# A change to a kernel

A Trainium2 kernel in Tile for eight cores. Each change is traced through the code before it is run; then its result is given, and at the end why.

## The reference

~~~python
import math
import jax, jax.numpy as jnp
from jax import lax
import numpy as np
D_MODEL = 1024
BATCH = 1
SEQ = 2048
DEPTH = 1
D_CONV = 512
CONV_K = 3
N_HEADS = 8
HEAD_DIM = 64
D_ATTN = N_HEADS * HEAD_DIM
N_IDX_HEADS = 8
IDX_DIM = 64
TOPK_MAX = 256
Q_BLOCK = 128
N_BUCKETS = 32
MAX_EXACT = 16
MAX_DISTANCE = 128
D_FF = -(-8 * D_MODEL // (3 * 256)) * 256
EPS = 1e-6
PROJ_SIZES = (
    D_CONV, D_CONV, D_CONV,
    D_ATTN, HEAD_DIM, HEAD_DIM,
    N_IDX_HEADS * IDX_DIM, IDX_DIM,
    N_IDX_HEADS,
    D_MODEL, D_MODEL,
)
N_PROJ = int(sum(PROJ_SIZES))
PROJ_SPLITS = [int(v) for v in np.cumsum(PROJ_SIZES)[:-1]]
kernel_name = "hybrid_shortconv_dsa_gated_block"
def rms_norm(x, g):
    xf = x.astype(jnp.float32)
    y = xf * lax.rsqrt(jnp.mean(xf * xf, axis=-1, keepdims=True) + EPS)
    return (y * g.astype(jnp.float32)).astype(x.dtype)
def rel_bucket(dist):
    n = jnp.maximum(dist, 0)
    large = MAX_EXACT + (jnp.log(jnp.maximum(n, 1).astype(jnp.float32) / MAX_EXACT)
                         / math.log(MAX_DISTANCE / MAX_EXACT)
                         * (N_BUCKETS - MAX_EXACT)).astype(jnp.int32)
    large = jnp.minimum(large, N_BUCKETS - 1)
    return jnp.where(n < MAX_EXACT, n, large)
def short_conv_mixer(gate_b, gate_c, x_a, conv_w):
    u = gate_c * x_a
    rhs = conv_w[:, None, :].astype(u.dtype)
    y = lax.conv_general_dilated(u, rhs, window_strides=(1,), padding=[(CONV_K - 1, 0)],
                                 dimension_numbers=("NWC", "WIO", "NWC"),
                                 feature_group_count=D_CONV)
    return gate_b * y
def dsa_attention(q, k, v, iq, ik, iw, rel_bias):
    bsz, seq_len = q.shape[0], q.shape[1]
    k_top = min(TOPK_MAX, seq_len // 4)
    n_blk = seq_len // Q_BLOCK
    iw = iw * (N_IDX_HEADS ** -0.5 * IDX_DIM ** -0.5)
    s_pos = jnp.arange(seq_len, dtype=jnp.int32)
    t_blocks = s_pos.reshape(n_blk, Q_BLOCK)
    def to_blocks(a):
        return jnp.moveaxis(a.reshape(bsz, n_blk, Q_BLOCK, *a.shape[2:]), 1, 0)
    gather = jax.vmap(lambda arr, ind: arr[ind])
    def block_fn(args):
        q_b, iq_b, iw_b, t_b = args
        dots = jnp.einsum("bthd,bsd->bths", iq_b, ik)
        score = jnp.einsum("bth,bths->bts", iw_b, jax.nn.relu(dots)).astype(jnp.float32)
        causal = s_pos[None, :] <= t_b[:, None]
        score = jnp.where(causal[None], score, -jnp.inf)
        _, idx = lax.top_k(score, k_top)
        valid = idx <= t_b[None, :, None]
        k_sel = gather(k, idx)
        v_sel = gather(v, idx)
        logits = jnp.einsum("bthd,btkd->bhtk", q_b, k_sel).astype(jnp.float32) * (HEAD_DIM ** -0.5)
        bias = rel_bias[rel_bucket(t_b[None, :, None] - idx)]
        logits = logits + jnp.moveaxis(bias, -1, 1).astype(jnp.float32)
        logits = jnp.where(valid[:, None], logits, -jnp.inf)
        p = jax.nn.softmax(logits, axis=-1).astype(v.dtype)
        o = jnp.einsum("bhtk,btkd->bthd", p, v_sel)
        return o.reshape(bsz, Q_BLOCK, D_ATTN)
    out = lax.map(block_fn, (to_blocks(q), to_blocks(iq), to_blocks(iw), t_blocks))
    return jnp.moveaxis(out, 0, 1).reshape(bsz, seq_len, D_ATTN)
def setup_float32(seed: int = 0) -> dict:
    key = jax.random.key(0)
    ks = jax.random.split(key, 16)
    f32 = jnp.float32
    nrm = lambda k, shape, scale: jax.random.normal(k, shape, f32) * scale
    return {
        "x": nrm(ks[0], (BATCH, SEQ, D_MODEL), 1.0),
        "g_mix": 1.0 + nrm(ks[1], (DEPTH, D_MODEL), 0.02),
        "w_in": nrm(ks[2], (DEPTH, D_MODEL, N_PROJ), D_MODEL ** -0.5),
        "b_gate": nrm(ks[3], (DEPTH, 2 * D_MODEL), 0.02),
        "conv_w": nrm(ks[4], (DEPTH, CONV_K, D_CONV), CONV_K ** -0.5),
        "w_branch_a": nrm(ks[5], (DEPTH, D_CONV, D_MODEL), D_CONV ** -0.5),
        "w_branch_b": nrm(ks[6], (DEPTH, D_ATTN, D_MODEL), D_ATTN ** -0.5),
        "w_out": nrm(ks[7], (DEPTH, D_MODEL, D_MODEL), D_MODEL ** -0.5),
        "rel_bias": nrm(ks[8], (N_BUCKETS, N_HEADS), 0.5),
        "g_ffn": 1.0 + nrm(ks[9], (DEPTH, D_MODEL), 0.02),
        "w_ffn_gate": nrm(ks[10], (DEPTH, D_MODEL, D_FF), D_MODEL ** -0.5),
        "w_ffn_up": nrm(ks[11], (DEPTH, D_MODEL, D_FF), D_MODEL ** -0.5),
        "w_ffn_down": nrm(ks[12], (DEPTH, D_FF, D_MODEL), D_FF ** -0.5),
        "g_final": 1.0 + nrm(ks[13], (D_MODEL,), 0.02),
    }
def reference_float32(x, g_mix, w_in, b_gate, conv_w, w_branch_a, w_branch_b, w_out, rel_bias,
              g_ffn, w_ffn_gate, w_ffn_up, w_ffn_down, g_final):
    bsz, seq_len, _ = x.shape
    for layer in range(DEPTH):
        h = rms_norm(x, g_mix[layer])
        proj = h @ w_in[layer]
        (c_b, c_c, c_x, q, k, v, iq, ik, iw, g_a, g_b) = jnp.split(proj, PROJ_SPLITS, axis=-1)
        y_a = short_conv_mixer(c_b, c_c, c_x, conv_w[layer]) @ w_branch_a[layer]
        attn = dsa_attention(q.reshape(bsz, seq_len, N_HEADS, HEAD_DIM), k, v,
                             iq.reshape(bsz, seq_len, N_IDX_HEADS, IDX_DIM), ik, iw, rel_bias)
        y_b = attn @ w_branch_b[layer]
        gates = jax.nn.sigmoid(jnp.concatenate([g_a, g_b], axis=-1) + b_gate[layer])
        merged = gates[..., :D_MODEL] * y_a + gates[..., D_MODEL:] * y_b
        x = x + merged @ w_out[layer]
        h2 = rms_norm(x, g_ffn[layer])
        x = x + (jax.nn.silu(h2 @ w_ffn_gate[layer]) * (h2 @ w_ffn_up[layer])) @ w_ffn_down[layer]
    return rms_norm(x, g_final)
_drawn_inputs = setup_float32
def setup_float32(seed=0):
    import zlib
    import numpy as np
    out = dict(_drawn_inputs(seed))
    spreads = {}
    factors = {'b_gate': 8.0, 'rel_bias': 3.096, 'g_ffn': 4.255, 'g_final': 2.743}
    for name, (base, spread) in spreads.items():
        noise = np.random.default_rng([zlib.crc32(name.encode()), seed]).standard_normal(out[name].shape)
        drawn = base * np.exp(spread * noise) if base else spread * noise
        out[name] = __import__('jax').numpy.asarray(drawn.astype(out[name].dtype))
    for name, factor in factors.items():
        out[name] = (out[name] * factor).astype(out[name].dtype)
    return out
def setup_inputs():
    return {k: jnp.asarray(v).astype(jnp.bfloat16) for k, v in setup_float32(0).items()}
def reference(**inputs):
    out = reference_float32(**{k: v.astype(jnp.float32) for k, v in inputs.items()})
    return jax.tree.map(lambda v: v.astype(jnp.bfloat16), out)
~~~

## The kernel

This version passes the check below. Parts that the changes do not touch are left out, as marked.

~~~python
import math
from contextlib import ExitStack
import numpy as np
import ml_dtypes
import concourse.bass as bass
from concourse import mybir
from concourse.libnrt import PhysicalAddress, get_dma_mask_from_physical, logical_to_physical_core_id
BF = mybir.dt.bfloat16
F32 = mybir.dt.float32
F16 = mybir.dt.float16
ALU = mybir.AluOpType
AF = mybir.ActivationFunctionType
AX = mybir.AxisListType
S, D, H, DFF, TOPK = 2048, 1024, 8, 2816, 256
NFB = DFF // 128
EPS = 1e-6
BIG = 1e30
N_ITER = (9, 10)
SAFE = 60.0
GROUPS = [list(range(8))]
def input_shard_spec():
    return {}
def _bucket(n):
    n = np.maximum(n, 0)
    with np.errstate(divide="ignore"):
        large = 16 + (
            np.log(np.maximum(n, 1).astype(np.float32) / np.float32(16))
            / np.float32(math.log(8.0))
            * np.float32(16)
        ).astype(np.int32)
    return np.where(n < 16, n, np.minimum(large, 31))
# ... lines 32 to 60 left out
    def phys(r):
        return logical_to_physical_core_id(arm.logical - arm.logical % 8 + r, arm.node_id_4 & 1, trn_type="TRN2")
# ... lines 63 to 74 left out
def kernel(tc, ins, outs):
    nc = tc.nc
    V, A, G, PE, SP = nc.vector, nc.scalar, nc.gpsimd, nc.tensor, nc.sync
# ... lines 78 to 91 left out
    ET = mybir.EngineType
    with ExitStack() as st:
# ... lines 94 to 101 left out
        def cst(shape, dt, name, **kw):
            return const.tile(shape, dt, name=name, **kw)
        def at(shape, dt, name, **kw):
            return att.tile(shape, dt, name=name, **kw)
        def small(name, n=1):
            return const.tile([128, n], F32, name=name)
        def pacc(shape=(128, 512), dt=F32):
            return acc.tile(list(shape), dt, name="acc", tag="acc")
        def pbig():
            return big.tile([128, 1024], F32, name="big", tag="big")
        def wload(src, c, n, after=None, late=False):
            if late:
                t = ffp.tile([128, c, n], BF, name="wf", tag="wf", bufs=4)
            else:
                t = wp.tile([128, c, n], BF, name="w", tag="w")
            d = SP.dma_start(out=t[:], in_=src)
            if after is not None:
                tc.add_manual_dep(d.ins, after.ins.name, mybir.DependencyInfo(mybir.DependencyClass.Sync, mybir.DependencyReason.DATA), reason="send first")
            return t
# ... lines 121 to 142 left out
        A.dma_start(out=grow[:], in_=ins["g_mix"][0:1, :])
        A.dma_start(out=ctab[:], in_=id_d[:, :])
        SP.dma_start(out=xh[0:2, :], in_=x[bass.ds((pid * 16 + 2046) % 2048, 2), :])
        A.dma_start(out=xh[2:32, :], in_=xb[bass.ds((pid * 16 + 126) // 128, 15), bass.ds((pid * 16 + 126) % 128, 2), :])
        for lo, hi in ((640, 712), (0, 128), (128, 640)):
            SP.dma_start(out=w_kvi[:, :, lo:hi], in_=w_in[:, :, 2048 + lo : 2048 + hi])
        w_q = wload(w_in[:, :, 1536:2048], 8, 512)
        SP.dma_start(out=tok[1][:], in_=tok_d[bass.ds(pid * 256 + 128, 128), :])
# ... lines 151 to 162 left out
        def warmup(n):
            for _ in range(n):
                ps = pacc()
                PE.matmul(ps[:], warm[:, 0:128], warm[:], start=True, stop=True)
        warmup(8)
        V.memset(mhalf[:], -0.5)
        V.memset(phalf[:], 0.5)
        V.memset(ones[:], 1.0)
        G.iota(iota8[:], pattern=[[1, 8]], base=0, channel_multiplier=0, allow_small_or_imprecise_dtypes=True)
        vw = at([128, 16, 65], BF, "vw")
        V.memset(vw[:, :, 64:65], 1.0)
        wsum = at([128, 2, 1152], BF, "wsum")
        G.memset(wsum[:], 0.0)
        iota = at([128, 1024], F16, "iota", tag="T5")
        G.iota(iota[:], pattern=[[1, 1024]], base=0, channel_multiplier=0, allow_small_or_imprecise_dtypes=True)
        past, tri = at([128, 1024], BF, "past"), at([128, 1024], BF, "tri")
        def rms(src, gb, dst, p, tag, sq="A", halves=1):
            ss, rs = small(f"ss{tag}"), small(f"rs{tag}")
            if sq == "A":
                A.activation(dst, src, AF.Square, accum_out=ss[:p, :])
            else:
                V.scalar_tensor_tensor(dst, src, 1.0, src, ALU.mult, ALU.mult, accum_out=ss[:p, :])
            V.tensor_scalar(ss[:p, :], ss[:p, :], 1.0 / D, EPS, ALU.mult, ALU.add)
            G.tensor_tensor(rs[:p, :], ss[:p, :], mhalf[:p, :], ALU.pow)
            def scale(k):
                n = D // halves
                sl = slice(n * k, n * k + n)
                V.scalar_tensor_tensor(dst[:, sl], src[:, sl], rs[:p, :], gb[:p, sl], ALU.mult, ALU.mult)
# ... lines 191 to 195 left out
        def transposed(src, dst, copies, idle=0):
            for k in range(2):
                tp = pacc([128, 4, 128], BF)
                for c in range(4):
                    PE.transpose(tp[:, c, :], src[:, 512 * k + 128 * c : 512 * k + 128 * c + 128], ident)
                warmup(idle)
                copies[k](dst[:, 4 * k : 4 * k + 4], tp[:].rearrange("p c (g t) -> p c g t", t=16) if len(dst.shape) == 4 else tp[:])
        every = at([64, 8, 3, 256], BF, "every", tag="T0")
        cc_cm = tc.collective(replica_groups=GROUPS, shared_outs=[every[:]], sems=1)
        cc = cc_cm.__enter__()
        gmix = pbig()
        for k in range(2):
            PE.matmul(gmix[:, 512 * k : 512 * k + 512], ones1, grow[:, 512 * k : 512 * k + 512], start=True, stop=True)
        warmup(6)
        pm0, pm0b, pm1, rm = small("pm0"), small("pm0b"), small("pm1"), small("rm", 2)
        sq = at([128, 512], BF, "sq", tag="on1")
        A.activation(hs[0][:, 0:512], xs[0][:, 0:512], AF.Square, scale=1 / 32, accum_out=pm0[:])
        V.scalar_tensor_tensor(sq[:], xs[0][:, 512:D], 1.0 / D, xs[0][:, 512:D], ALU.mult, ALU.mult, accum_out=pm0b[:])
        A.activation(hs[1][:], xs[1][:], AF.Square, scale=1 / 32, accum_out=pm1[:])
        V.tensor_scalar(pm0[:], pm0[:], pm0b[:], EPS, ALU.add, ALU.add)
        G.tensor_tensor(rm[:, 0:1], pm0[:], mhalf[:], ALU.pow)
        def scaled(s, k):
            sl = slice(512 * k, 512 * k + 512)
            V.scalar_tensor_tensor(hs[s][:, sl], xs[s][:, sl], rm[:, s : s + 1], gmix[:, sl], ALU.mult, ALU.mult)
        scaled(0, 0)
        V.tensor_scalar(pm1[:], pm1[:], EPS, None, ALU.add)
        G.tensor_tensor(rm[:, 1:2], pm1[:], mhalf[:], ALU.pow)
        scaled(0, 1), scaled(1, 0), scaled(1, 1)
        transposed(hs[0], hTg[:, :, 0:8, 2:18], (A.copy, A.copy), 2)
        transposed(hs[1], hTg[:, :, 8:16, 2:18], (A.copy, V.tensor_copy), 1)
        sch = rms(xh[:], gmix, hh[:], 32, "mh")
        def mm_cols(ps, wt, lo, n, halo=False):
            if not halo:
                ps = ps.rearrange("n (g t) -> n g t", t=16)
            for c in range(8):
                PE.matmul(ps, wt[:, c, lo : lo + n], hT[:, c, :] if halo else hTg[:, c, :, 2:18], start=c == 0, stop=c == 7)
        mine = at([64, 3, 256], BF, "mine")
        iwT = at([8, 256], BF, "iwT")
        ps = pacc([72, 256])
        mm_cols(ps[:], w_kvi, 640, 72)
        A.copy(mine[:, 1, :], ps[0:64, :])
        V.tensor_copy(iwT[:], ps[64:72, :])
        ps = pacc([128, 256])
        mm_cols(ps[:], w_kvi, 0, 128)
        A.copy(mine[:, 0, :], ps[0:64, :])
        last = V.tensor_copy(mine[:, 2, :], ps[64:128, :])
        sch(0)
        cc.remote_dma_broadcast_einops(
            every[:].rearrange("p r i t -> p r (i t)"), mine[:].rearrange("p i t -> p (i t)"),
            remote_sem=cc.sems[0], repeat="R p f -> S p R f")
        cc.wait_inc(cc.sems[0], 16, acquire=[every[:]])
        cc_cm.__exit__(None, None, None)
        w_g = [wload(w_in[:, :, 2760:3272], 8, 512, after=last)]
        w_cx = wload(w_in[:, :, 1024:1536], 8, 512)
        w_cc = wload(w_in[:, :, 512:1024], 8, 512)
        w_cb = wload(w_in[:, :, 0:512], 8, 512)
        w_g += [wload(w_in[:, :, 2760 + 512 * i : 3272 + 512 * i], 8, 512) for i in range(1, 4)]
        SP.dma_start(out=gffn[:], in_=ins["g_ffn"][0].partition_broadcast(128))
        w_a = wload(wa_d, 4, 1024)
        w_b = wload(wb_d, 4, 1024)
        w_o = [wload(wo_d[:, :, 512 * i : 512 * i + 512], 8, 512) for i in range(2)]
        iqG = at([64, 16, 8, 16], BF, "iqG")
        qT = at([128, 4, 256], BF, "qT")
        rdiff = cst([128, 8], F32, "rdiff")
        rhi = cst([128, 8], BF, "rhi")
        for b in range(4):
            ps = pacc([128, 256])
            mm_cols(ps[:], w_kvi, 128 + 128 * b, 128)
            for par in range(2):
                (V.tensor_copy if par else A.copy)(iqG[:, :, 2 * b + par, :], ps[64 * par : 64 * par + 64, :].rearrange("p (g t) -> p g t", t=16))
        tp = pacc([128, 8, 32], BF)
        for c in range(8):
            PE.transpose(tp[:, c, :], hh[:, 128 * c : 128 * c + 128], ctab[0:32, 0:32])
        V.tensor_copy(hTg[:, :, :, 0:2], tp[:].rearrange("p c (g t) -> p c g t", t=2))
        ps = pacc([128, 2, 8, 16])
        PE.matmul(ps[:].rearrange("p s g t -> p (s g t)"), headrow, iwT[:], start=True, stop=True)
        for s in range(2):
            V.tensor_tensor(wsum[:, s].rearrange("p (g x) -> p g x", x=144)[:, :, 0:16], ps[:, s], own16[:, None, :].broadcast_to([128, 8, 16]), ALU.mult)
        def q_unit(b):
            ps = pacc([128, 256])
            mm_cols(ps[:], w_q, 128 * b, 128)
            A.mul(qT[:, b, :], ps[:], 0.125)
        for b in range(3):
            q_unit(b)
        biasT = at([128, 2, 4, 32], BF, "biasT")
        def bias_unit():
            ps = pacc([128, 2, 4, 4, 8])
            for j in range(2):
                for g in range(4):
                    o = 128 * (1 - j) + 12 - 4 * g
                    PE.matmul(ps[:, j, g], oh[:, o : o + 128], bd[:].rearrange("p i h -> p (i h)"), start=j == 0 and g == 0, stop=True, skip_group_check=True)
            for par in range(2):
                for j in range(2):
                    V.tensor_copy(biasT[:, par, :, 16 * j : 16 * j + 16], ps[:, j].rearrange("p g i h -> p h (g i)")[:, par::2])
        pT = cst([128, 28], F32, "pT")
        pTh = cst([128, 16], F32, "pTh")
        yaT = cst([128, 4, 256], BF, "yaT")
        cv = {}
        def conv_part(b, k):
            halo = k < 2
            ps = pacc([128, 288 if halo else 256])
            mm_cols(ps[:], (w_cx, w_cc, w_cb)[k], 128 * b, 128, halo=halo)
            t = const.tile([128, 288], F32, name=f"cv{k}", tag=f"cv{k}", bufs=1 if k == 2 else 2)
            A.copy(t[:, : 288 if halo else 256], ps[:])
            cv[k] = t
            if k == 1:
                u = cv[0]
                uv = u[:].rearrange("p (g t) -> p g t", t=18)
                y = const.tile([128, 16, 16], F32, name="y", tag="y", bufs=1)
                cv["y"] = y
                G.tensor_tensor(u[:], u[:], t[:], ALU.mult)
                def tap(d):
                    return pT[:, 4 * d + b : 4 * d + b + 1, None].broadcast_to([128, 16, 16])
                G.tensor_tensor(y[:], uv[:, :, 0:16], tap(0), ALU.mult)
                tv = t[:, 0:256].rearrange("p (g t) -> p g t", t=16)
                for d in (1, 2):
                    G.tensor_tensor(tv, uv[:, :, d : 16 + d], tap(d), ALU.mult)
                    G.tensor_tensor(y[:], y[:], tv, ALU.add)
            if k == 2:
                G.tensor_tensor(yaT[:, b, :], t[:, 0:256], cv["y"][:].rearrange("p g t -> p (g t)"), ALU.mult)
        ev = every[:].rearrange("p r i (b t) -> p i b r t", t=16)
        wins = [at([128 - 64 * i, 2048], BF, f"win{i}") for i in range(2)]
        wv = at([64, 2048], BF, "wv", tag="T4")
        def spread(dst, lo, i, s, eng):
            o = dst[lo : lo + 64, 1024 * s : 1024 * s + 1024].rearrange("p (b r t) -> p b r t", r=8, t=16)
            eng(o, ev[:, i, 8 * s : 8 * s + 8])
        sqq = cst([128, 1024], BF, "sqq", tag="mt")
        sqk = cst([128, 2048], BF, "sqk", tag="xr0")
        bmax, nmax, lim, prod, flag = small("bmax"), small("nmax", 2), small("lim"), small("prod", 4), small("flag")
        nmb, okb = cst([128, 2], BF, "nmb"), cst([1, 1], BF, "okb")
        unsafe = cst([1, 1], mybir.dt.int32, "unsafe")
        def squares():
            G.tensor_tensor(sqq[:], qT[:].rearrange("p h t -> p (h t)"), qT[:].rearrange("p h t -> p (h t)"), ALU.mult)
            G.tensor_tensor(sqk[:], wins[0][:], wins[0][:], ALU.mult)
        def norms():
            ps = big.tile([128, 24], F32, name="big", tag="big")
            for c in range(24):
                src = sqq[:, 128 * c : 128 * c + 128] if c < 8 else sqk[:, 128 * c - 1024 : 128 * c - 896]
                PE.matmul(ps[:, c : c + 1], src, ones[:, 0:1], start=True, stop=True, skip_group_check=True)
            V.tensor_reduce(nmb[:, 0:1], ps[:, 0:8], AX.X, ALU.max)
            V.tensor_reduce(nmb[:, 1:2], ps[:, 8:24], AX.X, ALU.max)
        def bias_bound():
            bd2 = cst([128, 32, 8], F32, "bd2", tag="on")
            V.tensor_tensor(bd2[:], relb[:], r31[:, None, :].broadcast_to([128, 32, 8]), ALU.subtract)
            V.tensor_reduce(bmax[:], bd2[:].rearrange("p b h -> p (b h)"), AX.X, ALU.max, apply_absolute_value=True)
            V.tensor_scalar(lim[:], bmax[:], -1.0, SAFE, ALU.mult, ALU.add)
            V.tensor_scalar(lim[:], lim[:], 0.0, None, ALU.max)
            V.tensor_tensor(lim[:], lim[:], lim[:], ALU.mult)
        def safety():
            ps = big.tile([1, 2, 128], BF, name="big", tag="big")
            for k in range(2):
                PE.transpose(ps[:, k, :], nmb[:, k : k + 1], ident)
            yield
            V.tensor_reduce(prod[0:1, 0:2], ps[:], AX.X, ALU.max)
            V.scalar_tensor_tensor(prod[0:1, 2:3], prod[0:1, 0:1], 0.5, prod[0:1, 1:2], ALU.mult, ALU.mult)
            V.tensor_tensor(okb[:], prod[0:1, 2:3], lim[0:1, :], ALU.is_lt)
            yield
            pf = big.tile([128, 1], F32, name="big", tag="big")
            PE.matmul(pf[:], ones1, okb[:], start=True, stop=True)
            yield
            V.tensor_scalar(unsafe[:], okb[:], -1.0, 1.0, ALU.mult, ALU.add)
            V.tensor_copy(flag[:], pf[:])
            yield
        class Sl:
            pass
        sl = [Sl(), Sl()]
        for s in range(2):
            o = sl[s]
            o.W = 1024 * (s + 1)
            o.ng = o.W // 512
            o.raw = at([128, o.W], F32, f"raw{s}", tag=("T3", "T6")[s])
            o.st6 = at([128, o.ng, 6], F32, f"st6{s}")
            for n in ("mu", "e2", "sd", "nlo", "wd", "sa", "sb", "y", "ny", "nz", "dd", "hi", "chi", "thr"):
                setattr(o, n, small(f"{n}{s}"))
            o.mv, o.v8 = small(f"mv{s}", 2), small(f"v8{s}", 8)
            o.cn, o.c2 = small(f"cn{s}", N_ITER[s]), small(f"c2{s}", N_ITER[s])
        need = small("need")
        for o in sl:
            V.memset(o.y[:], 0.5)
            V.memset(o.ny[:], -0.5 + 2.0**-22)
        V.memset(need[:], sl[0].W - 2 * TOPK + 0.5)
        def scores(s, relu_dve, extra=None):
            o = sl[s]
            q = 2 * s
            items = [[(q, 7, 512, 0), (q, 6, 512, 512)], [(q, 5, 512, 0), (q, 4, 512, 512)],
                      [(q, 3, 512, 0), (q, 2, 384, 512), (q, 0, 128, 896)],
                      [(q, 1, 256, 0), (q + 1, 7, 512, 512), (q + 1, 5, 256, 256)],
                      [(q + 1, 6, 384, 0), (q + 1, 4, 128, 384)]]
            items += [[(q, g, 512, 0), (q, g - 1, 512, 512)] for q in range(2 * s) for g in (7, 5, 3, 1)]
            if s == 0:
                assert TOPK == 256
                items = items[:2] + [[(0, 3, 512, 0), (0, 2, 384, 512), (1, 4, 128, 896)], [(1, 7, 512, 0), (1, 5, 256, 512)], [(1, 6, 384, 0)]]
            n = len(items)
            lasts = {}
            for i, it in enumerate(items):
                for k, (q, g, w, at_) in enumerate(it):
                    lasts[q] = (i, k)
            rts, scs = {}, {}
            def dots(i):
                d = pbig()
                w_ = 0
                for q, g, w, a in items[i]:
                    PE.matmul(d[:, a : a + w], iqG[:, 8 * s + g].rearrange("p h t -> p (h t)"),
                              wins[1][0:64, 512 * q : 512 * q + w], start=True, stop=True, skip_group_check=True)
                    w_ = max(w_, a + w)
                r = att.tile([128, 1024], BF, name="r", tag="r", bufs=6)
                if relu_dve(i):
                    V.tensor_scalar(r[:, 0:w_], d[:, 0:w_], 0.0, None, ALU.max)
                else:
                    A.activation(r[:, 0:w_], d[:, 0:w_], AF.Relu)
                rts[i] = r
            def sums(i):
                r = rts.pop(i)
                done = []
                for k, (q, g, w, a) in enumerate(items[i]):
                    new = q not in scs
                    if new:
                        scs[q] = pacc()
                    last = lasts[q] == (i, k)
                    PE.matmul(scs[q][:, 0:w], wsum[:, s, 128 * g : 128 * g + 128], r[:, a : a + w], start=new, stop=last, skip_group_check=True)
                    if last:
                        done.append(q)
                if s:
                    for q in done:
                        stats(q)
                    ready.extend(done)
            def stats(q):
                z = 512 * (q - 2 * s)
                if z >= 0:
                    V.tensor_tensor(scs[q][:], scs[q][:], past[:, z : z + 512], ALU.mult)
                V.bn_stats(o.st6[:, q, :], scs[q][:])
            o.stats = stats
            def masked(g):
                sc = scs.pop(g)
                q = 512 * (g - o.ng + 2)
                r = o.raw[:, 512 * g : 512 * g + 512]
                A.copy(r, sc[:])
                if q >= 0:
                    G.tensor_tensor(r, r, tri[:, q : q + 512], ALU.add)
            ready, held = [], []
            for i in range(0, n, 2):
                dots(i)
                if i + 1 < n:
                    dots(i + 1)
                if i >= 2:
                    sums(i - 2), sums(i - 1)
                for g in held:
                    masked(g)
                held, ready[:] = list(ready), []
                if extra and i in extra:
                    extra[i]()
            for i in range((n - 1) // 2 * 2, n):
                sums(i)
            for g in held:
                masked(g)
            def fin():
                if s:
                    for g in list(scs):
                        masked(g)
                    return
                new_s16(0)
                for g in list(scs):
                    sc = scs.pop(g)
                    h = slice(512 * g, 512 * g + 512)
                    PE.matmul(sc[:], ident, tri[:, h], start=False, stop=True, skip_group_check=True)
                    A.activation(o.s16[:, h], sc[:], AF.Relu, bias=o.sb[:], scale=o.sa[:])
                    A.activation(o.raw[:, h], sc[:], AF.Identity, bias=o.nlo[:])
            return fin
        def bracket(s):
            o, tk = sl[s], tok[s]
            mv, mu, e2, sd = o.mv, o.mu, o.e2, o.sd
            V.bn_aggr(mv[:], o.st6[:].rearrange("p g s -> p (g s)"))
            V.tensor_scalar(mu[:], mv[:, 0:1], tk[:, 0:1], None, ALU.mult)
            V.scalar_tensor_tensor(e2[:], mv[:, 0:1], mv[:, 0:1], mv[:, 1:2], ALU.mult, ALU.add)
            V.tensor_tensor(sd[:], mu[:], mu[:], ALU.mult)
            V.scalar_tensor_tensor(e2[:], e2[:], tk[:, 0:1], sd[:], ALU.mult, ALU.subtract)
            V.tensor_scalar(e2[:], e2[:], 0.0, None, ALU.max)
# ... lines 473 to 475 left out
            def rest():
                V.scalar_tensor_tensor(o.nlo[:], sd[:], tk[:, 1:2], mu[:], ALU.mult, ALU.subtract)
                V.tensor_scalar(o.wd[:], o.wd[:], sd[:], tk[:, 4:5], ALU.mult, ALU.add)
                V.reciprocal(o.sa[:], o.wd[:])
                V.tensor_tensor(o.sb[:], o.nlo[:], o.sa[:], ALU.mult)
            return rest
        def new_s16(s):
            o = sl[s]
            o.s16 = at([128, o.W], F16, f"s16{s}", tag=("TL2", "TL1")[s])
            o.j = at([128, o.W], F16, f"j16{s}", tag=("T5", "T0")[s])
        def normalized():
            o, n = sl[1], 1024
            new_s16(1)
            A.activation(o.s16[:, 0:n], o.raw[:, 0:n], AF.Relu, bias=o.sb[:], scale=o.sa[:])
            V.tensor_scalar(o.raw[:, n:], o.raw[:, n:], o.nlo[:], 0.0, ALU.add, ALU.max)
            V.tensor_scalar(o.s16[:, n:], o.raw[:, n:], o.sa[:], None, ALU.mult)
        def clamped():
            o = sl[1]
            A.activation(o.raw[:, 0:1024], o.raw[:, 0:1024], AF.Relu, bias=o.nlo[:])
        def search(s, *its, mid=()):
            o = sl[s]
            mid = list(mid)
            for i in its:
                V.tensor_scalar(o.j[:], o.s16[:], o.y[:], 0.0, ALU.is_ge, ALU.add, accum_out=o.cn[:, i : i + 1])
                if mid and i == its[-1]:
                    mid.pop(0)()
                V.tensor_scalar(o.dd[:], o.cn[:, i : i + 1], float(TOPK), 0.5, ALU.is_ge, ALU.subtract)
                V.scalar_tensor_tensor(o.y[:], o.dd[:], 2.0 ** -(i + 1), o.y[:], ALU.mult, ALU.add)
        def search0(*its):
            o = sl[0]
            for i in its:
                y, z = ((o.ny, o.nz), (o.nz, o.ny))[i % 2]
                A.activation(o.j[:], o.s16[:], AF.Sign, bias=y[:], accum_out=o.cn[:, i : i + 1])
                A.activation(o.dd[:], o.cn[:, i : i + 1], AF.Sign, bias=need[:])
                A.activation(z[:], o.dd[:], AF.Identity, bias=y[:], scale=-(2.0 ** -(i + 2)))
        def to_dve(n):
            o = sl[0]
            V.tensor_scalar(o.y[:], (o.ny, o.nz)[n % 2][:], -1.0, None, ALU.mult)
            V.tensor_scalar(o.cn[:, 0:n], o.cn[:, 0:n], 0.5, float(o.W // 2), ALU.mult, ALU.add)
# ... lines 515 to 532 left out
        def flip_mask(s, q, eng):
            o = sl[s]
            if q == 0:
                o.mT = at([128, o.W // 128, 128], BF, f"mT{s}", tag=("T8", "T4")[s])
            ps = pacc([128, 8, 128], BF)
            for g in range(8):
                PE.transpose(ps[:, g, :], o.sel[:, 1024 * q + 128 * g : 1024 * q + 128 * g + 128], ident)
            eng(o.mT[:, 8 * q : 8 * q + 8, :], ps[:])
        gate = cst([128, 16, 256], BF, "gate")
        mg = cst([128, 8, 256], BF, "mg")
        def gate_unit(b):
            ps = pacc([128, 256])
            mm_cols(ps[:], w_g[b // 4], 128 * (b % 4), 128)
            A.activation(gate[:, b, :], ps[:], AF.Tanh, bias=pTh[:, b : b + 1], scale=0.5)
        def a_unit(b):
            ps = pacc([128, 2, 256])
            for e in range(2):
                for c in range(4):
                    PE.matmul(ps[:, e, :], w_a[:, c, 128 * (b + e) : 128 * (b + e) + 128], yaT[:, c, :], start=c == 0, stop=c == 3)
            V.scalar_tensor_tensor(gate[:, b : b + 2, :], gate[:, b : b + 2, :], 1.0, ps[:], ALU.add, ALU.mult)
# ... lines 553 to 558 left out
        def fill(n, keep=0):
            for _ in range(min(n, len(units) - keep)):
                units.pop(0)()
        attnT = cst([128, 4, 256], BF, "attnT")
        def exact(s, on):
            W, nch = 1024 * (s + 1), 8 * (s + 1)
            sel = sl[s].sel
            L = at([128, W], F32, "xl", tag="T0")
            P = at([128, W], BF, "xp", tag="T5")
            off = at([128, W], F32, "xo", tag="T6")
            PT = at([128, 16, 128], BF, "xt", tag="T3")
            qh = att.tile([128, 8, 128], BF, name="xq", tag="r", bufs=6)
            q1 = att.tile([128, 128], BF, name="xq1", tag="r", bufs=6)
            bh = att.tile([128, 8, 32], BF, name="xbh", tag="r", bufs=6)
            zb = att.tile([128, 288], BF, name="xz", tag="r", bufs=6)
            m, den = small(f"xm{s}"), small(f"xd{s}")
            V.tensor_scalar(off[:], sel[:], 1.0, BIG, ALU.subtract, ALU.mult)
            V.memset(zb[:], 0.0)
            for par in range(2):
                V.tensor_copy(qh[0:64, par::2, :], qT[64 * par : 64 * par + 64, :, 128 * s : 128 * s + 128])
                V.tensor_copy(bh[:, par::2, :], biasT[:, par])
            onv = on[:].rearrange("p h a d -> p (h a) d")
            with tc.For_i(0, 8) as h:
                V.tensor_copy(zb[:, None, 128:160], bh[:, bass.ds(h, 1), :])
                V.tensor_copy(q1[0:64, None, :], qh[0:64, bass.ds(h, 1), :])
                for g in range(W // 512):
                    ps = pacc()
                    near = [c for c in range(4 * g, 4 * g + 4) if c - 8 * s >= -1]
                    PE.matmul(ps[:], q1[0:64, :], wins[0][0:64, 512 * g : 512 * g + 512], start=True, stop=not near, skip_group_check=True)
                    for c in near:
                        o, z = 128 * (c - 4 * g), 128 - 16 * (c - 8 * s)
                        PE.matmul(ps[:, o : o + 128], zb[:, z : z + 128], ident, start=False, stop=True, skip_group_check=True)
                    V.tensor_tensor(L[:, 512 * g : 512 * g + 512], ps[:], sel[:, 512 * g : 512 * g + 512], ALU.mult)
                V.tensor_tensor(L[:], L[:], off[:], ALU.add)
# ... lines 593 to 605 left out
        def attend(s, extra=None, pool=(), before=None, steps=None):
# ... lines 607 to 609 left out
            def qk(c):
                j = c - 8 * s
                lo = 16 * max(j, 0)
                n = 128 - lo
                b0, b1 = (16 if j < 0 else 0), (16 if j == 7 else 32)
                L = pbig()
                Lv = L[:].rearrange("p (a x) -> p a x", a=2)[:, :, 0 : 4 * n].rearrange("p a (h t) -> p a h t", h=4)
                for par in range(2):
                    PE.matmul(Lv[:, par], wins[0][64 * par : 64 * par + 64, 128 * c : 128 * c + 128],
                              qT[64 * par : 64 * par + 64, :, 128 * s + lo : 128 * s + 128], start=True, stop=j < -1, skip_group_check=True)
                if j >= -1:
                    for par in range(2):
                        PE.matmul(Lv[:, par, :, 0 : b1 - b0], ident, biasT[:, par, :, b0:b1], start=False, stop=True, skip_group_check=True)
                p = att.tile([128, 8, 128], BF, name="p", tag="r", bufs=6)
                if lo:
                    G.memset(p[:, :, 0:lo], 0.0)
                A.activation(p[:, :, lo:].rearrange("p (a h) t -> p a h t", a=2), Lv, AF.Exp, scale=flag[:])
                pms[c] = p
            def mul(c):
                lo = 16 * max(c - 8 * s, 0)
                p = pms[c]
                (G if c in pool else V).tensor_tensor(p[:, :, lo:], p[:, :, lo:], ob.mT[:, c, None, lo:].broadcast_to([128, 8, 128 - lo]), ALU.mult)
            def pv(c):
                pm = pms.pop(c)
                for par in range(2):
                    for hp in range(4):
                        PE.matmul(o[par][:, hp, :], pm[:, 4 * par + hp, :], vw[:, c, :], start=c == 0 and hp == 0, stop=c == nch - 1, skip_group_check=True)
            qk(0), qk(1)
            yield
# ... lines 639 to 643 left out
            for c in range(0, nch, 2):
                if c == 0:
                    o += [pacc([128, 4, 65]) for _ in range(2)]
                if c + 4 < nch:
                    for d in range(2):
                        qk(c + 4 + d)
                        if extra and d - 2 + c in extra and c == 0:
                            extra[d - 2]()
                pv(c), pv(c + 1)
                if c + 2 < nch:
                    mul(c + 2)
                if steps and c in steps:
                    search(0, *steps[c], mid=[lambda: mul(c + 3)])
                elif c + 2 < nch:
                    mul(c + 3)
                if extra and c in extra:
                    extra[c]()
            yield
            rec = small(f"rec{s}", 8)
            on = att.tile([128, 4, 2, 64], BF, name=f"on{s}", tag=f"on{s}")
            for par in range(2):
                V.reciprocal(rec[:, 4 * par : 4 * par + 4], o[par][:, :, 64])
                V.scalar_tensor_tensor(on[:, :, par, :], o[par][:, :, 0:64], 0.5, rec[:, 4 * par : 4 * par + 4, None].broadcast_to([128, 4, 64]), ALU.mult, ALU.mult)
            def flip():
                ps = pacc([128, 4, 128], BF)
                for hp in range(4):
                    PE.transpose(ps[:, hp, :], on[:, hp].rearrange("p a d -> p (a d)"), ident)
                V.tensor_copy(attnT[:, :, 128 * s : 128 * s + 128], ps[:])
            yield flip, on
        x1 = [cst([128, D], F32, f"x1{s}", tag=f"xr{s}") for s in range(2)]
        h2T = cst([128, 8, 2, 128], BF, "h2T")
        sf, x1g = [small(f"sf{s}", 2) for s in range(2)], {}
        def post_b(s, b):
            cs = slice(128 * s, 128 * s + 128)
            ps = pacc([128, 4, 128])
            for e in range(4):
                for c in range(4):
                    PE.matmul(ps[:, e, :], w_b[:, c, 128 * (b + e) : 128 * (b + e) + 128], attnT[:, c, cs], start=c == 0, stop=c == 3)
            t = at([128, 4, 128], F32, "mt", tag=("T3", "T5", "T8", "T4")[2 * s + b // 4])
            V.scalar_tensor_tensor(t[:], gate[:, 8 + b : 12 + b, cs], 1.0, ps[:], ALU.add, ALU.mult)
            (V if b else G).tensor_tensor(mg[:, b : b + 4, cs], t[:], gate[:, b : b + 4, cs], ALU.add)
        def post_o(s, n, between=None):
            cs = slice(128 * s, 128 * s + 128)
            ps = pacc()
            for c in range(8):
                if c == 5 and between:
                    between()
                PE.matmul(ps[:], mg[:, c, cs], w_o[n][:, c, :], start=c == 0, stop=c == 7)
            h = slice(512 * n, 512 * n + 512)
            V.tensor_tensor(x1[s][:, h], ps[:], xs[s][:, h], ALU.add)
            if n == 0:
                x1g[s] = at([128, D], F32, f"x1g{s}", tag=("T0", "T6")[s])
            A.activation(hs[s][:, h], x1[s][:, h], AF.Square, scale=1 / 32, accum_out=sf[s][:, n : n + 1])
            (V if n else G).tensor_tensor(x1g[s][:, h], x1[s][:, h], gffn[:, h], ALU.mult)
        def post_n(s):
            V.tensor_scalar(sf[s][:, 0:1], sf[s][:, 0:1], sf[s][:, 1:2], EPS, ALU.add, ALU.add)
            G.tensor_tensor(sf[s][:, 1:2], sf[s][:, 0:1], mhalf[:], ALU.pow)
            V.tensor_scalar(hs[s][:, 0:512], x1g[s][:, 0:512], sf[s][:, 1:2], None, ALU.mult)
            A.activation(hs[s][:, 512:D], x1g[s][:, 512:D], AF.Copy, scale=sf[s][:, 1:2])
        def post_t(s):
            transposed(hs[s], h2T[:, :, s, :], (A.copy, V.tensor_copy))
        def ffw(q):
            n = min(512, DFF - 512 * q)
            return [wload(d[:, :, 512 * q : 512 * q + n], 8, n, late=q > 1) for d in (wg_d, wu_d)]
        def ffn_slot(q, ws, b, s):
            pg, pu = pacc([128, 4, 128]), pacc([128, 4, 128])
            for w, p in zip(ws, (pg, pu)):
                for e in range(4):
                    for c in range(8):
                        PE.matmul(p[:, e, :], w[:, c, 128 * (b + e) : 128 * (b + e) + 128], h2T[:, c, s, :], start=c == 0, stop=c == 7)
            f = 4 * q + b
            sg = ffp.tile([128, 4, 128], F32, name="sg", tag="sg", bufs=3)
            A.activation(sg[:], pg[:], AF.Silu)
            V.tensor_tensor(ff[:, f : f + 4, s, :], sg[:], pu[:], ALU.mult)
        def ffn_both(q, ws, b):
            pg, pu = pacc([128, 2, 256]), pacc([128, 2, 256])
            for w, p in zip(ws, (pg, pu)):
                for e in range(2):
                    for c in range(8):
                        PE.matmul(p[:, e, :], w[:, c, 128 * (b + e) : 128 * (b + e) + 128], h2T[:, c].rearrange("p s t -> p (s t)"), start=c == 0, stop=c == 7)
            f = 4 * q + b
            sg = ffp.tile([128, 2, 256], F32, name="sg", tag="sg", bufs=3)
            A.activation(sg[:], pg[:], AF.Silu)
            V.tensor_tensor(ff[:, f : f + 2].rearrange("p f s t -> p f (s t)"), sg[:], pu[:], ALU.mult)
        for s in range(2):
            spread(wins[1], 0, 1, s, V.tensor_copy)
        V.tensor_scalar(past[:], iota[:], tok[1][:, 6:7], None, ALU.is_le)
        V.tensor_scalar(tri[:], iota[:], tok[1][:, 6:7], -BIG, ALU.is_gt, ALU.mult)
        for lo in (0, 64):
            for s in range(2):
                spread(wins[0], lo, 0, s, G.tensor_copy)
        for s in range(2):
            spread(wv, 0, 2, s, G.tensor_copy)
        def values():
            for q in range(2):
                ps = pacc([128, 8, 64], BF)
                for g in range(8):
                    c = 8 * q + g
                    PE.transpose(ps[:, g, :], wv[:, 128 * c : 128 * c + 128], ctab[0:64, 0:64])
                A.copy(vw[:, 8 * q : 8 * q + 8, 0:64], ps[:])
        bd = cst([128, 4, 8], BF, "bd")
        def small_inputs():
            ps = pacc([128, 28], BF)
            PE.transpose(ps[:], prow[:], ctab[0:28, 0:28])
            V.tensor_copy(pT[:], ps[:])
            V.tensor_scalar(pTh[:], pT[:, 12:28], 0.5, None, ALU.mult)
            V.tensor_scalar(pT[:, 0:12], pT[:, 0:12], 0.5, None, ALU.mult)
            V.tensor_scalar(hTg[:, :, 0, 0:2], hTg[:, :, 0, 0:2], hflag[:], None, ALU.mult)
            V.tensor_tensor(rdiff[:], rel4[:], r31[:], ALU.subtract)
            V.tensor_copy(rhi[:], rdiff[:])
            V.memset(bd[:], 0.0)
            for i in range(4):
                V.tensor_copy(bd[32 * i : 32 * i + 32, i, :], rhi[32 * i : 32 * i + 32, :])
        units.insert(5, bias_unit)
        units.insert(7, values)
        fin1 = scores(1, lambda i: i % 2 == 1, {0: lambda: q_unit(3), 2: small_inputs, 6: squares, 10: bias_bound})
        r1 = bracket(1)
        def begin(s, fin, rest):
            fin()
            rest()
            normalized()
        safe = safety()
        fin0 = scores(0, lambda i: False, {
            0: lambda: (fill(1), begin(1, fin1, r1), norms(), search(1, 0), fill(1)),
            2: lambda: (next(safe), search(1, 1), next(safe), fill(1)),
            4: lambda: (next(safe), search(1, 2), next(safe), clamped(), fill(1)),
        })
        f0, res = [], []
        a0 = attend(0, {0: lambda: fill(1), 4: lambda: fill(1)}, before=lambda: res.append(next(a1)))
        extra1 = {
            -2: lambda: fill(1), -1: lambda: fill(1),
            4: lambda: fill(1), 6: lambda: next(f0[0]),
            8: lambda: (next(f0[0]), fill(1)), 10: lambda: next(f0[0]), 12: lambda: next(a0),
            14: lambda: (flip_mask(0, 0, V.tensor_copy), next(a0))}
        a1 = attend(1, extra1, pool=(9, 11, 13), steps={0: (5,), 2: (6, 7), 4: (8,)})
        sl[0].stats(0)
        fill(2)
        next(a1)
        search(1, 3)
        sl[0].stats(1)
        r0 = bracket(0)
        fill(2)
        next(a1)
# ... lines 787 to 796 left out
        for k, _ in enumerate(finish_top(1)):
# ... lines 798 to 801 left out
            if k > 0:
                fill(1)
        flip_mask(1, 0, V.tensor_copy), flip_mask(1, 1, A.copy)
        to_dve(5)
        danger = nc.values_load(unsafe[0:1, 0:1], min_val=0, max_val=1)
# ... lines 807 to 828 left out
        ff = ffp.tile([128, NFB, 2, 128], BF, name="ff")
# ... lines 830 to 843 left out
        fin = [ffp.tile([128, 8, D], BF, name=f"fin{s}") for s in range(2)]
        with tc.collective(replica_groups=GROUPS, shared_outs=[f[:] for f in fin], sems=14) as c2:
            for s in range(2):
                x2 = ffp.tile([128, D], F32, name="x2", tag="x2")
                xg = ffp.tile([128, D], F32, name="xg", tag="xg")
                o = ffp.tile([128, D], BF, name=f"o{s}")
                sp = small(f"sp{s}", 3)
                rs = small(f"rs{s}")
                for i, (lo, n) in enumerate(((0, 512), (512, 384), (896, 128))):
                    sl = slice(lo, lo + n)
                    ps = pacc()
                    for f in range(NFB):
# ... lines 856 to 868 left out
                def store(r, src):
                    SP.dma_start(out=rows[:, r], in_=src)
# ... lines 871 to 874 left out
~~~

## The check

Each version is built for the chip and then run in the instruction-level simulator with its race detector on. The run must end, and the outputs must be finite and agree with the reference within bounds. A version can fail by a data race, a semaphore race, a deadlock, NaN or inf, wrong values, a read of memory that it has not written, or a refusal by the build. The simulator fills memory that was never written with NaN and refuses most reads of bytes that still belong to an earlier tile. Tile gives a tile its slot at its first write; tiles of one tag take their slots in the order in which the code first writes them, while other ready work may be reordered; a deadlock over slots is found when the kernel is built.

## Change 1, to the kernel above

~~~diff
--- before.py
+++ after.py
@@ -254,7 +254,7 @@
         w_a = wload(wa_d, 4, 1024)
         w_b = wload(wb_d, 4, 1024)
         w_o = [wload(wo_d[:, :, 512 * i : 512 * i + 512], 8, 512) for i in range(2)]
-        iqG = at([64, 16, 8, 16], BF, "iqG")
+        iqG = at([128, 8, 8, 16], BF, "iqG")
         qT = at([128, 4, 256], BF, "qT")
         rdiff = cst([128, 8], F32, "rdiff")
         rhi = cst([128, 8], BF, "rhi")
@@ -262,7 +262,9 @@
             ps = pacc([128, 256])
             mm_cols(ps[:], w_kvi, 128 + 128 * b, 128)
             for par in range(2):
-                (V.tensor_copy if par else A.copy)(iqG[:, :, 2 * b + par, :], ps[64 * par : 64 * par + 64, :].rearrange("p (g t) -> p g t", t=16))
+                pr = ps[64 * par : 64 * par + 64, :].rearrange("p (g e t) -> p g e t", e=2, t=16)
+                for e in range(2):
+                    (V.tensor_copy if par else A.copy)(iqG[64 - 64 * e : 128 - 64 * e, :, 2 * b + par, :], pr[:, :, e])
         tp = pacc([128, 8, 32], BF)
         for c in range(8):
             PE.transpose(tp[:, c, :], hh[:, 128 * c : 128 * c + 128], ctab[0:32, 0:32])
@@ -314,7 +316,7 @@
             if k == 2:
                 G.tensor_tensor(yaT[:, b, :], t[:, 0:256], cv["y"][:].rearrange("p g t -> p (g t)"), ALU.mult)
         ev = every[:].rearrange("p r i (b t) -> p i b r t", t=16)
-        wins = [at([128 - 64 * i, 2048], BF, f"win{i}") for i in range(2)]
+        wins = [at([128, 2048], BF, f"win{i}") for i in range(2)]
         wv = at([64, 2048], BF, "wv", tag="T4")
         def spread(dst, lo, i, s, eng):
             o = dst[lo : lo + 64, 1024 * s : 1024 * s + 1024].rearrange("p (b r t) -> p b r t", r=8, t=16)
@@ -377,26 +379,28 @@
         def scores(s, relu_dve, extra=None):
             o = sl[s]
             q = 2 * s
-            items = [[(q, 7, 512, 0), (q, 6, 512, 512)], [(q, 5, 512, 0), (q, 4, 512, 512)],
-                      [(q, 3, 512, 0), (q, 2, 384, 512), (q, 0, 128, 896)],
-                      [(q, 1, 256, 0), (q + 1, 7, 512, 512), (q + 1, 5, 256, 256)],
-                      [(q + 1, 6, 384, 0), (q + 1, 4, 128, 384)]]
-            items += [[(q, g, 512, 0), (q, g - 1, 512, 512)] for q in range(2 * s) for g in (7, 5, 3, 1)]
+            items = [[(q, 3, 512, 0), (q, 6, 512, 512)], [(q, 7, 512, 0), (q, 2, 384, 512)],
+                     [(q, 5, 512, 0), (q, 0, 128, 512), (q + 1, 6, 384, 640)],
+                     [(q + 1, 7, 512, 0), (q + 1, 4, 128, 512)],
+                     [(q, 1, 256, 0), (q, 4, 512, 512), (q + 1, 5, 256, 256)]]
+            items += [[(q, g, 512, 0), (q, h, 512, 512)] for q in range(2 * s) for g, h in ((3, 6), (7, 2), (5, 0), (1, 4))]
             if s == 0:
                 assert TOPK == 256
-                items = items[:2] + [[(0, 3, 512, 0), (0, 2, 384, 512), (1, 4, 128, 896)], [(1, 7, 512, 0), (1, 5, 256, 512)], [(1, 6, 384, 0)]]
+                items = [[(0, 3, 512, 0), (0, 6, 512, 512)], [(0, 7, 512, 0), (0, 2, 384, 512)],
+                         [(1, 7, 512, 0), (0, 4, 512, 512)], [(0, 5, 512, 0), (1, 6, 384, 512), (1, 4, 128, 896)], [(1, 5, 256, 0)]]
             n = len(items)
             lasts = {}
             for i, it in enumerate(items):
                 for k, (q, g, w, at_) in enumerate(it):
                     lasts[q] = (i, k)
-            rts, scs = {}, {}
+            rts, scs, begun = {}, {}, set()
             def dots(i):
                 d = pbig()
                 w_ = 0
                 for q, g, w, a in items[i]:
-                    PE.matmul(d[:, a : a + w], iqG[:, 8 * s + g].rearrange("p h t -> p (h t)"),
-                              wins[1][0:64, 512 * q : 512 * q + w], start=True, stop=True, skip_group_check=True)
+                    lo = 64 - 64 * (g % 2)
+                    PE.matmul(d[:, a : a + w], iqG[lo : lo + 64, (8 * s + g) // 2].rearrange("p h t -> p (h t)"),
+                              wins[1][lo : lo + 64, 512 * q : 512 * q + w], start=True, stop=True, skip_group_check=True)
                     w_ = max(w_, a + w)
                 r = att.tile([128, 1024], BF, name="r", tag="r", bufs=6)
                 if relu_dve(i):
@@ -412,7 +416,10 @@
                     if new:
                         scs[q] = pacc()
                     last = lasts[q] == (i, k)
-                    PE.matmul(scs[q][:, 0:w], wsum[:, s, 128 * g : 128 * g + 128], r[:, a : a + w], start=new, stop=last, skip_group_check=True)
+                    lo, n_ = (0, 128) if q == 2 * s + 1 and g == 7 else (64 * (g // 4), 64)
+                    first = (q, lo) not in begun and (q, 0, 128) not in begun
+                    begun.update(((q, lo), (q, lo, n_)))
+                    PE.matmul(scs[q][lo : lo + n_, 0:w], wsum[:, s, 128 * g + lo : 128 * g + lo + n_], r[:, a : a + w], start=first, stop=last, skip_group_check=True)
                     if last:
                         done.append(q)
                 if s:
@@ -726,7 +733,8 @@
             A.activation(sg[:], pg[:], AF.Silu)
             V.tensor_tensor(ff[:, f : f + 2].rearrange("p f s t -> p f (s t)"), sg[:], pu[:], ALU.mult)
         for s in range(2):
-            spread(wins[1], 0, 1, s, V.tensor_copy)
+            for lo in (0, 64):
+                spread(wins[1], lo, 1, 1 - s, A.copy if lo and not s else V.tensor_copy)
         V.tensor_scalar(past[:], iota[:], tok[1][:, 6:7], None, ALU.is_le)
         V.tensor_scalar(tri[:], iota[:], tok[1][:, 6:7], -BIG, ALU.is_gt, ALU.mult)
         for lo in (0, 64):
~~~

### Trace

1. The diff, in order.
 - `iqG`: `[64, 16, 8, 16]` becomes `[128, 8, 8, 16]`, 4096 to 2048 bytes a partition.
 - The `iqG` copies are split by block parity `e`.
 - `wins[1]` grows from 64 to 128 partitions with the same 4096 bytes of row.
 - `items` is reordered for both slots.
 - `dots` takes partitions `lo = 64 - 64 * (g % 2)` of `iqG` and `wins[1]`.
 - `sums` writes half of the partitions of `scs[q]`, with `begun` choosing `start`.
 - `spread` fills `wins[1]` at 0 and 64, one of the four copies on ScalarE.

2. Who writes the new `iqG` bytes? `ps` holds 256 tokens as 16 blocks of 16; `"p (g e t)"` gives 8 pairs, so `pr[:, :, e]` is [64, 8, 16], equal to the destination. For e=0 (even blocks) the destination is 64:128, for e=1 it is 0:64. Over b=0..3 and par=0,1 the head index `2 * b + par` covers 0..7. All 128 partitions are written. The reader takes g=6, s=1: lo=64, index 14//2=7, which is the even member of pair 7, block 14. For g=7: lo=0, index 7, block 15. Both agree with the writer, as 8s is even. The copies read PSUM on VectorE and ScalarE, which is legal.

3. Who writes `wins[1][64:128]`? `spread(wins[1], lo, 1, 1 - s, ...)` runs lo=0 and 64 for halves 1 and 0, so all 2048 columns in both halves of the partitions are written from `ev[:, 1]`. The moving and stationary operands of each dot therefore start at the same partition, 0 or 64. SBUF space does not grow: `iqG` shrinks, and a 64-partition tile already reserves its bytes on every partition.

4. Can two row tiles meet in one PSUM bank? K=64 at partitions 0 and 64 are different row tiles, and the Trainium skill's PSUM page says such writes into one bank and quadrant collide without arbitration. `pbig()` is 1024 fp32, so columns 0..511 and 512..1023 are separate banks. Slot 1:
 - item 0: g=3 in the first bank, g=6 in the second;
 - item 1: g=7, g=2;
 - item 2: g=5 first; g=0 at 512..639 and g=6 at 640..1023 second;
 - item 3: g=7; g=4 at 512;
 - item 4: g=1 at 0..255 and g=5 at 256..511 first; g=4 second;
 - the rest: (3,6), (7,2), (5,0), (1,4).
 Slot 0: 3/6, 7/2, 7/4, 5 then 6 at 512..895 and 4 at 896..1023, and 5 alone. Odd blocks are always in the first bank and even ones in the second. The collision question closes: one bank of a tile sees one row tile. A later tile in the slot waits for the ReLU that reads the earlier one.

5. Do the widths still cover each causal range? For q=2s, blocks 0..3 take 128, 256, 384, 512 and blocks 4..7 take 512. For q=2s+1, blocks 4..7 take 128, 256, 384, 512. Each block appears once per q in both lists, as before. ReLU reads `0:w_`; the packed pieces leave no gap below `w_` (item 3: 0..639; item 4: 0..1023). No unwritten column is read.

6. Is half the stationary operand enough? `wsum[:, s]` holds weights at `144*g..144*g+15`, so the window starting at 128g has them at rows 16g..16g+15 and zeros elsewhere. Blocks 0..3 lie in rows 0..63 and 4..7 in rows 64..127, matching `64 * (g // 4)`. Each half is two whole quadrants.

7. Does `first` begin each region exactly once? Slot 0, q=0: g=3 starts rows 0..63, then g=6 starts rows 64..127; the clears are per quadrant, so neither disturbs the other. Slot 0, q=1: item 2 runs g=7 with `lo, n_ = (0, 128)`, start=True, adding `(1, 0)` and `(1, 0, 128)`. Item 3 then runs g=6: `(q, 0, 128)` is in `begun`, so first is False and it accumulates. Slot 0 is sound.

8. Slot 1, q=2: g=3 and g=6 in item 0 start the two halves at width 512, and the rest accumulate. q=0 and q=1 start the same way at their (3, 6) item.

9. Slot 1, q=3, in the order `sums` issues it. Item 2 holds `(q + 1, 6, 384, 640)`: g=6 gives lo=64, n_=64. Neither `(3, 64)` nor `(3, 0, 128)` is in `begun`, so start=True; rows 64..127, columns 0..383 are written, the real scores being rows 96..111. `begun` gains `(3, 64)` and `(3, 64, 64)`.
 Item 3 holds `(q + 1, 7, 512, 0)`: lo=0, n_=128. The test is `(q, lo) not in begun and (q, 0, 128) not in begun`, that is `(3, 0)` and `(3, 0, 128)`. Both are absent, so first is True again. This matmul has start=True over 128 partitions and 512 columns, including rows 64..127.

10. Does the second start really destroy the g=6 sums? The Trainium skill's PSUM page says a `first_mm` matmul clears the bits and overwrites its outputs. Rows 96..111 of g=7's stationary operand are zero (step 6), so those rows become 0. g=4 in item 3 and g=5 in item 4 accumulate only zeros there. TensorE matmuls complete in program order, and `sums(2)` precedes `sums(3)`, so no schedule saves it. Nothing later adds g=6 for q=3 again. `skip_group_check=True` stands on the call, and all values remain finite.

11. What follows? In slot 1, the 16 queries of block 14 on each core, 128 tokens in all, see score 0 for keys 1536..1919 in place of the indexer's score. The copy in `masked(3)` and `bn_stats` take these zeros. Some 256 or more visible, recent keys are compared with the top-256 threshold as 0. Scores have signed weights, and 256 of about 1800 keys are kept, so the threshold lies in the positive part. Recent keys that belong to the selection are dropped and others take their places; recent keys also carry the distance bias, enlarged by 3.096. Attention for these tokens changes in substance, well beyond rounding.

12. Other places. `scs[3]` opens at item 2 rather than 3, in the same loop trip (i=4 calls `sums(2), sums(3)`), before that trip's held copies, so the set of live `acc` tiles is like the former one. The `ident` add in `fin` covers all rows, which slot 0 has initialised. Bodies of `bracket` and `finish_top` are partly left out, but they only consume the corrupted scores.

13. Forecast: no collision, space fault or unwritten read appears; the certain fault is the second start for q=3, g=7 in slot 1, which erases block 6's sums on every schedule. The outputs should be finite and wrong in 128 rows. The remaining doubt is whether the bounds notice that many tokens.

Verdict before the run: it gives wrong values (chance of passing: 7 in 100).

### Result

The version gave wrong values.

~~~text
AssertionError: relative error 3.665566e-02 > 2e-2
assert 0.03665566151682517 < 0.02
~~~

## Trying a fix

Steps 9 and 10 found it: the error 3.665566e-02 against the bound 2e-2 fits block 6's erased sums for q=3, slot 1. The repair can put the full-height g=7 start before g=6; swapping two items does so, while slot 0's list already has that order.

~~~diff
--- before.py
+++ after.py
@@ -381,6 +381,6 @@
             q = 2 * s
             items = [[(q, 3, 512, 0), (q, 6, 512, 512)], [(q, 7, 512, 0), (q, 2, 384, 512)],
+                     [(q + 1, 7, 512, 0), (q + 1, 4, 128, 512)],
                      [(q, 5, 512, 0), (q, 0, 128, 512), (q + 1, 6, 384, 640)],
-                     [(q + 1, 7, 512, 0), (q + 1, 4, 128, 512)],
                      [(q, 1, 256, 0), (q, 4, 512, 512), (q + 1, 5, 256, 256)]]
             items += [[(q, g, 512, 0), (q, h, 512, 512)] for q in range(2 * s) for g, h in ((3, 6), (7, 2), (5, 0), (1, 4))]
~~~

Now g=7 starts all 128 rows and 512 columns of `scs[3]`; g=4, 6 and 5 then add to them. Both items stay in one loop trip, so `scs[3]` still opens at item 2 and n stays 13. Each bank of `d` keeps one row tile and no byte is added. ReLU widths become 640 and 1024, without gaps. The remaining risk is a second numerical fault hidden by the first. Chance of passing: 90 in 100.

The patched version passed the check.

The pass confirms that opening `scs[3]` with block 7 restores the sums within the bounds, and shows no second fault in the simulator; the patched version was not run on a chip. The patch cures the fault with the same matmuls and no added wait, so no part of the change is given up. The `first` test still relies on item order; `sums` could instead enforce the full-height opening.

## Why change 1 failed

The deciding rule is from the Trainium skill's PSUM page: a first matmul clears the written bits of its bank in the quadrants it writes and overwrites its outputs. Before the change `start=new` fired once per q, and every matmul covered 128 rows. The page says such a cleared group gives wrong numbers and no error, so a chip would be harmed too (not run).

The trace in hindsight. The forecast was right; steps 9 and 10 decided it. Step 5 is false in one point: slot 0's list has no blocks 0 and 1 for q=0, so not every block appears there; the earlier kernel's list leaves out the same two, so the change loses nothing by it. Step 12 passes over that in slot 1 q=2 now ends at item 4 instead of item 3, so `scs[2]` is copied out one loop trip later; the patched version shares this and passed. Step 11's claim that the threshold is positive is an estimate that the printed lines do not establish. Step 12 says that `bracket` and `finish_top` are partly left out; the body of `finish_top` is not printed at all, and the verdict does not rest on either. The result settles step 13's doubt whether the bounds notice 128 tokens. The patched version, which changes only the item order, supports steps 2, 3 and 6 on the split operands in the simulator; nothing printed says that the simulator reports two row tiles in one bank, so step 4 rests on its own count.

To carry over. When a PSUM accumulator is opened in partition parts, run the start rule in issue order and check that no later start in that bank touches a quadrant whose group is still open, or writes over sums still needed.
